# A change to a kernel

A Trainium2 kernel in raw Bass. Each change is traced through the code before it is run; then its result is given, and at the end why.

## The inputs

From the reference program:

~~~python
D_MODEL = 2048
BATCH = 1
SEQ = 256
DEPTH = 1
DN_HEADS = 16
DN_DK = 128
DN_DV = 128
DN_CONV = 4
DN_CHUNK = 64
DN_QK = DN_HEADS * DN_DK
DN_V = DN_HEADS * DN_DV
DA_HEADS = 16
DA_HEAD_DIM = 64
DA_V_DIM = 2 * DA_HEAD_DIM
DA_QK = DA_HEADS * 2 * DA_HEAD_DIM
DA_V = DA_HEADS * DA_V_DIM
Q_BLOCK = 128
D_FF = -(-8 * D_MODEL // (3 * 256)) * 256
DEEPNORM_ALPHA = (2 * DEPTH) ** 0.25
DEEPNORM_BETA = (8 * DEPTH) ** -0.25
LN_EPS = 1e-5
RMS_EPS = 1e-6
IN_SIZES = (DN_QK, DN_QK, DN_V, DN_V, DN_HEADS, DN_HEADS, DA_QK, DA_QK, DA_V, D_MODEL, D_MODEL)
D_IN = sum(IN_SIZES)
kernel_name = 'hybrid_gdn_diffattn_alibi_deepnorm'
_drawn_inputs = setup_inputs
def setup_inputs(seed: int = 0) -> dict:
    key = jax.random.key(seed)
    ks = jax.random.split(key, 16)
    f32 = jnp.float32
    bounds = _partition_bounds()
    def dense(k, shape, fan_in, gain=1.0):
        return jax.random.normal(k, shape, f32) * (gain * fan_in ** -0.5)
    col_scale = np.ones((D_IN,), np.float32)
    col_scale[bounds[2]:bounds[3]] = DEEPNORM_BETA
    col_scale[bounds[8]:bounds[9]] = DEEPNORM_BETA
    x = jax.random.normal(ks[0], (BATCH, SEQ, D_MODEL), f32)
    w_in = dense(ks[1], (DEPTH, D_MODEL, D_IN), D_MODEL) * jnp.asarray(col_scale)
    conv_w = dense(ks[2], (DEPTH, DN_CONV, 2 * DN_QK + DN_V), DN_CONV)
    a_log = jnp.log(jax.random.uniform(ks[3], (DEPTH, DN_HEADS), f32, 1.0, 16.0))
    dt = jnp.exp(jax.random.uniform(ks[4], (DEPTH, DN_HEADS), f32, math.log(1e-3), math.log(1e-1)))
    dt_bias = dt + jnp.log(-jnp.expm1(-dt))
    dn_norm_w = 1.0 + 0.02 * jax.random.normal(ks[5], (DEPTH, DN_DV), f32)
    da_lambda = 0.1 * jax.random.normal(ks[6], (DEPTH, 4, DA_HEAD_DIM), f32)
    da_norm_w = 1.0 + 0.02 * jax.random.normal(ks[7], (DEPTH, DA_V_DIM), f32)
    w_branch_a = dense(ks[8], (DEPTH, DN_V, D_MODEL), DN_V, DEEPNORM_BETA)
    w_branch_b = dense(ks[9], (DEPTH, DA_V, D_MODEL), DA_V, DEEPNORM_BETA)
    w_out = dense(ks[10], (DEPTH, D_MODEL, D_MODEL), D_MODEL, DEEPNORM_BETA)
    ln_g = 1.0 + 0.02 * jax.random.normal(ks[11], (DEPTH, 2, D_MODEL), f32)
    ln_b = 0.02 * jax.random.normal(ks[12], (DEPTH, 2, D_MODEL), f32)
    w_gate = dense(ks[13], (DEPTH, D_MODEL, D_FF), D_MODEL, DEEPNORM_BETA)
    w_up = dense(ks[14], (DEPTH, D_MODEL, D_FF), D_MODEL, DEEPNORM_BETA)
    w_down = dense(ks[15], (DEPTH, D_FF, D_MODEL), D_FF, DEEPNORM_BETA)
    return {'x': x, 'w_in': w_in, 'conv_w': conv_w, 'a_log': a_log, 'dt_bias': dt_bias,
            'dn_norm_w': dn_norm_w, 'da_lambda': da_lambda, 'da_norm_w': da_norm_w,
            'w_branch_a': w_branch_a, 'w_branch_b': w_branch_b, 'w_out': w_out,
            'ln_g': ln_g, 'ln_b': ln_b, 'w_gate': w_gate, 'w_up': w_up, 'w_down': w_down}
def setup_inputs(seed=0):
    import zlib
    import numpy as np
    out = dict(_drawn_inputs(seed))
    spreads = {}
    factors = {'a_log': 3.048, 'dn_norm_w': 8.0, 'da_lambda': 3.354, 'da_norm_w': 8.0}
    for name, (base, spread) in spreads.items():
        noise = np.random.default_rng([zlib.crc32(name.encode()), seed]).standard_normal(out[name].shape)
        drawn = base * np.exp(spread * noise) if base else spread * noise
        out[name] = __import__('jax').numpy.asarray(drawn.astype(out[name].dtype))
    for name, factor in factors.items():
        out[name] = (out[name] * factor).astype(out[name].dtype)
    return out
~~~

## The kernel

This version passes the check below. Parts that the changes do not touch are left out, as marked.

~~~python
import math
from contextlib import ExitStack
import numpy as np
import concourse.bass as bass
from concourse import mybir
F32 = mybir.dt.float32
I32 = mybir.dt.int32
F32R = mybir.dt.float32r
ALU = mybir.AluOpType
ACT = mybir.ActivationFunctionType
X = mybir.AxisListType.X
P = 128
D = 2048
SEQ = 256
TOK = SEQ // P
KC = D // P
HEADS = 16
HB = 4
NB = HEADS // HB
CH = 64
SB = 32
CONV = 4
D_FF = -(-8 * D // (3 * 256)) * 256
NG = 512
TK = 2
CONV_SLOTS = [(8, 10), (16, 18), (24, 26)]
DA_TURN = [(21, 23), (27, 29)]
DA_TURN_FIRST = [(10, 12), (18, 20)]
# ... lines 29 to 34 stand in the diff
ROUNDS = 5
TPG = KC // TK
RING = 4
AHEAD = 3
ALPHA = 2.0 ** 0.25
# ... lines 40 to 44 left out
BODY = 4 * TPG
N_DN, N_DA = 0, NB * BODY
N_GB = N_DA + NB * BODY
N_BR = N_GB + BODY
N_OUT = N_BR + 2 * BODY
N_FFN = N_OUT + BODY
N_TILES = N_FFN + 2 * TPG * FG + 4 * (D_FF // P // TK)
# ... lines 52 to 54 left out
for _n, _w in [("ident", P), ("after", P), ("same", P), ("upto", CH), ("eye", CH), ("incl", CH),
# ... lines 56 to 65 left out
SC = {"beta": (0, 8), "g": (8, 16), "eg": (16, 24), "tail": (24, 32)}
# ... lines 67 to 69 left out
def build(nc, xT, xrow, weights, w_ab, consts, early, params, lam_in, ln_in, out):
    ctx = ExitStack()
    def sb(name, shape, dt=F32):
        return ctx.enter_context(nc.sbuf_tensor(name, shape, dt))
    def sem(name):
        return ctx.enter_context(nc.semaphore(name))
    with ctx:
        act_x = sb("act_x", [P, 2, KC, SEQ], F32R)
        act_a = sb("act_a", [P, 2, KC, SEQ], F32R)
# ... lines 79 to 88 left out
        Tc = tmp("Tc", [P, 8, SB])
        TTc = tmp("TTc", [P, 8, SB])
        Pc = tmp("Pc", [P, 8, SB])
        masks = tmp("masks", [P, 7, SB])
# ... lines 93 to 99 left out
        act_b = sb("act_b", [P, 2, KC, SEQ], F32R)
        gates = sb("gates", [P, 2, TOK, D])
        y = gates[:, 0]
        lnp = gates[:, 1]
        raw = sb("raw", [P, RING, TK, NG])
        whi = sb("whi", [P, RING, TK, NG], F32R)
        wlo = sb("wlo", [P, RING, TK, NG], F32R)
        cst = sb("cst", [P, NCONST])
        par = sb("par", [P, NPARAM])
        scal = sb("scal", [P, NB, NSC])
        cur = sb("cur", [P, NSC])
        cw = sb("cw", [P, 3, HB, CONV])
        sm = sb("sm", [P, 72])
        dsm = sb("dsm", [P, NDS])
        half = sb("half", [P, 8])
        lam = sb("lam", [P, 2])
        g_all = sb("g_all", [P, TOK * HEADS])
        pz = sb("pz", [P, 4, TOK * HEADS])
        lnst = sb("lnst", [P, TOK, 4, 6])
        lnmv = sb("lnmv", [P, TOK, 2])
        hraw = sb("hraw", [P, TOK, NG])
# ... lines 121 to 128 stand in the diff
        def c(name):
            a, b = CONST[name]
            return cst[:, a:b]
        def s_(name):
# ... lines 133 to 137 left out
        C8 = [b[:, 0:8 * SB].rearrange("p (h d) -> p h d", h=8) for b in B]
# ... lines 139 to 152 left out
        w_ab2 = act_a[:, 0, 0:4, :].rearrange("p a b -> p (a b)").rearrange("p (k c) -> p k c", c=4 * HEADS)
# ... lines 154 to 160 left out
        def stay(i):
            return [flat(act_b[:, f, 4 * i:4 * i + 4, :]).rearrange("p (k n) -> p k n", k=TK) for f in range(2)]
# ... lines 163 to 187 left out
        once = """pe_passed pe_ab pe_abT act_ab2 dve_ab2 act_abT dve_two pe_sc0 act_pro dve_pro dve_sc0 act_tot dve_lam act_lam
            dve_x1 pe_x1T act_x1T dve_x1T pe_y act_var act_sig act_xn pro_chain ln_chain""".split()
        counted = """pe_conv dve_conv act_silu dve_cw act_tap
            dve_rows pe_dt act_decay pe_ktok act_sqk dve_ktail pe_kk dve_at dve_t act_tt pe_p dve_p pe_t
            pe_p21 act_p21 pe_x21 act_x21 pe_v dve_v pe_kq dve_qk
# ... lines 193 to 199 stand in the diff
                self.eng, self.sem, self.base, self.n = eng, sm_, base, 0
            def __call__(self, ins):
                self.n += 1
                ins.then_inc(self.sem, 1)
                self.eng.wait_ge(self.sem, self.base + self.n)
        def hi(buf, k, n, t0=0, t1=SEQ):
            return buf[:, 0, bass.ds(k, n), t0:t1]
        def lo(buf, k, n, t0=0, t1=SEQ):
            return buf[:, 1, bass.ds(k, n), t0:t1]
        def ffn_walk(eng, up, down):
            n, g, cnt = N_FFN, 4 * NB + 2 + NB + 2, NB
            up(n, g, cnt, None)
            with eng.Fori(1, 4) as f:
                up(n + 2 * TPG * f, g + f, cnt + f, (act_x, 4 * (f - 1)))
            up(n + 2 * TPG * 4, g + 4, cnt + 4, (act_x, 12))
            n, g, cnt = n + 2 * TPG * 5, g + 5, cnt + 5
            down(0, n, g, TPG, act_x, cnt, (act_b, 0))
            n, g = n + 4 * TPG, g + 2
            up(n, g, cnt, None)
            with eng.Fori(1, 3) as f:
                up(n + 2 * TPG * f, g + f, cnt + f, (act_b, 4 * f))
            up(n + 2 * TPG * 3, g + 3, cnt + 3, (act_b, 12))
            n, g, cnt = n + 2 * TPG * 4, g + 4, cnt + 4
            down(1, n, g, TPG, act_b, cnt, (act_x, 0))
            n, g = n + 4 * TPG, g + 2
            up(n, g, cnt, None)
            up(n + 2 * TPG, g + 1, cnt + 1, (act_x, 4))
            n, g, cnt = n + 4 * TPG, g + 2, cnt + 2
            down(2, n, g, 2 * (FG - 8), act_x, cnt, (act_x, 8))
        block = ctx.enter_context(nc.Block())
        @block.sync
        def _(sp):
# ... lines 232 to 261 left out
            sp.wait_ge(N["dve_oT2"], 1 + HEADS)
            for g in range(2):
                sp.dma_start(xres[g], xrow[g]).then_inc(xres_full[g], 16)
            for i in range(6):
                later(out_m + i)
                if i == 1:
                    sp.wait_ge(N["dve_m"], 1 + NB)
# ... lines 269 to 275 left out
            at = out_m + 6
# ... lines 277 to 287 left out
        def _(pe):
# ... lines 289 to 320 left out
            def prologue(s):
# ... lines 322 to 341 left out
                if s == 8:
                    pe.wait_ge(N["dve_pro"], 1)
                    mm(B[2][:, 0:32], c("same"), g_all[:, :])
                    mm(B[2][:, 32:64], c("after"), g_all[:, :]).then_inc(N["pe_sc0"], 1)
# ... lines 346 to 500 left out
            def da_turn(j, which, half, e, first):
# ... lines 502 to 504 left out
                pe.wait_ge(N["dve_oT2"], 1 + HB * j - (1 if which == 0 and not first else 0))
                for i in range(2):
                    for t in range(TOK):
                        h = 2 * half + i
                        last = nc.tensor.transpose(B[0][:, i * SEQ + t * P:i * SEQ + (t + 1) * P],
                                                   hraw[:, t, h * P:(h + 1) * P], ident)
                last.then_inc(N["pe_qkT"], 1)
            def da_mix(j, s, turning):
                for h, s0 in enumerate(HEAD_SLOTS):
# ... lines 514 to 523 left out
                    if s == s0 + 4:
# ... lines 525 to 527 left out
                        for i in range(3):
                            last = nc.tensor.transpose(B[3][:, i * P:(i + 1) * P], pr[:, 0, i * P:(i + 1) * P], ident)
                        last.then_inc(N["pe_pT"], 1)
                    if s == s0 + 5:
                        pe.wait_ge(N["act_pT"], 1 + HB * j + h + 1)
                        mm(B[3][:, 0:P], pT[:, 0:P], vda[:, 0, h * P:(h + 1) * P])
                        mm(B[3][:, P:2 * P], pT[:, P:2 * P], vda[:, 0, h * P:(h + 1) * P], True, False)
                        mm(B[3][:, P:2 * P], pT[:, 2 * P:3 * P], vda[:, 1, h * P:(h + 1) * P], False, True
                           ).then_inc(N["pe_pv"], 1)
                    if s == s0 + 7:
                        if h == HB - 1 and turning:
                            pe.wait_ge(N["act_qkT"], 1 + 4 * (j + 1) + 2)
                        pe.wait_ge(N["dve_oh2"], 1 + HB * j + h + 1)
                        pe.wait_ge(N["dve_oT2"], 1 + HB * j + h)
                        pe.wait_ge(N["dve_oT"], 1 + 2 * NB)
# ... lines 543 to 549 stand in the diff
                    for i in range(4):
                        last = nc.tensor.transpose(B4[t][:, i, :], hraw[:, t, i * P:(i + 1) * P], ident)
                last.then_inc(N["pe_mT"], 1)
            def body(n, g, a, mixes=(), before=None):
                for i in range(4):
# ... lines 555 to 566 left out
            body(0, 0, act_x, [prologue, lambda s: dn_conv(0, s), lambda s: dn_build(0, s)], x_ready)
            with pe.Fori(1, NB) as j:
                body(j * BODY, 2 * j, act_x, [lambda s: dn_scan(j - 1, s), lambda s: dn_conv(j, s),
# ... lines 570 to 575 left out
            body(N_DA, 2 * NB, act_x, [lambda s: dn_scan(NB - 1, s, True), lambda s: da_turns(0, s, True)])
            with pe.Fori(1, NB) as j:
                body(N_DA + j * BODY, 2 * NB + 2 * j, act_x,
                     [lambda s: da_mix(j - 1, s, True), lambda s: da_turns(j, s, False)])
            body(N_GB, 4 * NB, act_x, [lambda s: da_mix(NB - 1, s, False)])
            def first_up(n, g):
                pe.wait_ge(evac[0], g)
                for t in range(TOK):
                    for f in range(TPG):
                        if f % 2 == 0:
                            pe.wait_ge(N["dve_x1T"], 4 * t + f // 2 + 1)
                        end = half_tile(n + f, ffn_at(f), act_a, TK * f, 0, t, f == 0, f == TPG - 1)
                        if t == 0 and f == 1:
                            turn_x1(0, 3)
                        if t == 0 and f >= 4:
# ... lines 591 to 610 stand in the diff
            def turn_x1(t, cq):
                i = 4 * t + cq
                pe.wait_ge(N["dve_x1"], i + 1)
                if i >= 4:
# ... lines 615 to 619 left out
            for i in range(4):
                pe.wait_ge(evac[i % 2], g0 + NB + i // 2)
                if i < 3:
                    for q in range(TPG):
                        s = i * TPG + q
# ... lines 625 to 631 stand in the diff
                        end = half_tile(m + q, out_at(q), act_x, TK * q, 1, 0, q == 0, q == TPG - 1)
                    end.then_inc(N["pe_y"], 1)
                    for o in range(TPG):
                        q = (o + RING) % TPG
                        half_tile(m + q, out_at(q), act_x, TK * q, 1, 1, o == 0, o == TPG - 1).then_inc(tile_used, 1)
# ... lines 637 to 644 stand in the diff
                    pe.wait_ge(evac[i % 2], g + i // 2)
                    if piece == 2 and i == 3:
                        for t in range(TOK):
                            for q in range(tiles):
                                s = 3 * tiles + q
                                end = half_tile(n + s, end_at(s), buf, TK * q, 1, t, q == 0, q == tiles - 1)
                                if t == 1:
                                    end.then_inc(tile_used, 1)
                                elif q == tiles - 1:
                                    end.then_inc(N["pe_y"], 1)
                        continue
                    for q in range(tiles):
# ... lines 657 to 664 stand in the diff
            def copy(o, i, scale=1.0):
                return nc.scalar.activation(o, i, ACT.Copy, scale=scale)
            def split(n, s):
                if isinstance(n, int) and n + s + AHEAD >= N_TILES:
                    return
                rounds, r = divmod(s + AHEAD, RING)
                act.wait_ge(raw_full[r], (16 // RING) * n + 16 * (rounds + 1))
                act.wait_ge(tile_used, n + s)
                copy(whi[:, r], raw[:, r]).then_inc(hi_done, 1)
            def split_to(m, used, at):
                act.wait_ge(raw_full[m % RING], 16 * (m // RING + 1))
                act.wait_ge(tile_used, used)
                copy(at[0], raw[:, m % RING]).then_inc(hi_done, 1)
            def x_in(i):
                a, b = XP[i]
                act.wait_ge(xt_full[i], 16)
                copy(act_x[:, 0, a:b, :], xt(a, b)).then_inc(x_hi, 1)
            def w_in(i):
                if i < HALVED:
                    act.wait_ge(half_full[i], 16)
                    copy(whi[:, i, 0], raw[:, i, 0]).then_inc(first_hi, 1)
                    act.wait_ge(raw_full[i], 16)
                    copy(whi[:, i, 1], raw[:, i, 1]).then_inc(hi_done, 1)
                else:
                    act.wait_ge(raw_full[i], 16)
                    copy(whi[:, i], raw[:, i]).then_inc(hi_done, 1)
# ... lines 691 to 696 left out
            copy(w_ab2[:, :, 0:2 * HEADS], w_first).then_inc(N["act_ab2"], 1)
            def prologue(s):
                if s == 4:
                    act.wait_ge(N["pe_ab"], 1)
                    copy(oh[0:4 * HEADS, :, :], B[0][0:4 * HEADS, 0:SEQ].rearrange("p (t d) -> p t d", t=TOK)
# ... lines 702 to 753 left out
            def dn_build(j, s):
# ... lines 755 to 775 left out
                if s == 27:
                    act.wait_ge(N["pe_p21"], 1 + j + 1)
                    copy(Pm[CH:P], B8[1][CH:P]).then_inc(N["act_p21"], 1)
                if s == 28:
                    act.wait_ge(N["pe_x21"], 1 + j + 1)
                    copy(TTf[0:CH, :, CH:P], B8[2][0:CH], -1.0).then_inc(N["act_x21"], 1)
            def dn_scan(j, s, alone=False):
                if s == 1:
                    act.wait_ge(N["pe_so"], 1 + 2 * j + 1)
                    copy(S[:, :, :], B4[2]).then_inc(N["act_s"], 1)
                    act.wait_ge(N["pe_so"], 1 + 2 * j + 2)
                    copy(od[:, 0], B4[3]).then_inc(N["act_o0"], 1)
# ... lines 788 to 794 left out
                if s - 1 in OT_SLOTS:
                    t = OT_SLOTS.index(s - 1)
                    act.wait_ge(N["pe_oT"], 1 + 2 * j + t + 1)
                    copy(hi(act_a, HB * j, HB, t * P, (t + 1) * P), B4[2 + t if alone else 0]).then_inc(N["act_oT"], 1)
# ... lines 799 to 834 left out
            def da_mix(j, s):
                for h, s0 in enumerate(HEAD_SLOTS):
                    if s == s0 + 1:
                        act.wait_ge(N["dve_mx"], 1 + HB * j + h + 1)
                        for r, (a, b) in enumerate([(0, P), (P, 3 * P)]):
                            for m in range(2):
                                i = 2 * r + m
                                last = nc.scalar.activation(pr[:, m, a:b], pr[:, m, a:b], ACT.Exp,
                                                            bias=sm[:, 28 + i:29 + i], accum_out=sm[:, 32 + i:33 + i])
                        last.then_inc(N["act_exp"], 1)
                for h, s0 in enumerate(HEAD_SLOTS):
                    if s == s0 + 4:
                        act.wait_ge(N["pe_pT"], 1 + HB * j + h + 1)
                        act.wait_ge(N["pe_pv"], 1 + HB * j + h)
                        copy(pT[:, :], B[3][:, 0:3 * P]).then_inc(N["act_pT"], 1)
                    if s == s0 + 5:
                        act.wait_ge(N["pe_pv"], 1 + HB * j + h + 1)
                        for t in range(TOK):
                            last = nc.scalar.activation(pr[:, 1, t * P:(t + 1) * P], B[3][:, t * P:(t + 1) * P],
                                                        ACT.Square, accum_out=sm[:, 40 + t:41 + t])
                        last.then_inc(N["act_oss"], 1)
                    if s == s0 + 7:
                        act.wait_ge(N["pe_oT2"], 1 + HB * j + h + 1)
                        copy(hi(act_b, HB * j + h, 1), B[0][:, 0:SEQ].unsqueeze(1)).then_inc(N["act_oT2"], 1)
# ... lines 859 to 866 left out
            def gates_late(s):
                if 24 <= s < 30:
                    a, i = divmod(s - 24, 4)
                    if s == 24:
                        act.wait_ge(evac[0], 4 * NB + 2)
                        act.wait_ge(evac[1], 4 * NB + 1)
# ... lines 873 to 891 stand in the diff
                nc.scalar.activation(yv, yv, ACT.Identity, bias=sm[:, 60 + t:61 + t], scale=sm[:, 58 + t:59 + t]
                                     ).then_inc(N["act_xn"], 1)
            def split_x1(t, cq):
                i = 4 * t + cq
                act.wait_ge(N["pe_x1T"], i + 1)
                copy(act_a[:, 0, 4 * cq:4 * cq + 4, t * P:(t + 1) * P], B4[i % 4]).then_inc(N["act_x1T"], 1)
            def split_ffn(f):
                split_to(N_FFN + f, N_FFN + f - TPG + 1, ffn_at(f))
# ... lines 900 to 906 stand in the diff
            split_ffn(1)
            for cq in range(4):
                normalize(0, 0, cq)
            for f in range(2, 6):
# ... lines 911 to 920 left out
            for f in range(8, 12):
                split_ffn(f)
            def up(n, g, cnt, place):
                first = isinstance(n, int) and n == N_FFN
# ... lines 925 to 932 stand in the diff
                        for t in range(TOK):
                            last = nc.scalar.activation(vda[:, t, :], pg[0][t][:, :], ACT.Silu)
                        last.then_inc(evac[0], 1)
            def down(piece, n, g, tiles, buf, cnt, place):
                for s in range(4 * tiles):
                    if piece < 2:
# ... lines 939 to 946 stand in the diff
                    normalize(1, t, cq)
        @block.gpsimd
        def _(pool):
            G = nc.gpsimd
            ch = Chain(pool, N["pool_chain"], 1)
# ... lines 952 to 961 left out
            for j in range(NB + 1):
                if j > 0:
                    pool.wait_ge(N["dve_qs"], 1 + j)
                    root(d_("rs"), d_("qs")).then_inc(N["pool_rs"], 1)
                if j < NB:
                    pool.wait_ge(N["dve_ss"], 1 + j + 1)
                    ch(root(d_("rk"), d_("ss")))
                    G.tensor_tensor(d_("rinv"), d_("rk"), d_("ss"), ALU.mult).then_inc(N["pool_rinv"], 1)
        @block.vector
        def _(dve):
            V = nc.vector
            def tt(o, a, b, op):
                return V.tensor_tensor(o, a, b, op)
            def ts(o, a, s1, op0, s2=None, op1=None):
                if op1 is None:
                    return V.tensor_scalar(o, a, s1, None, op0)
                return V.tensor_scalar(o, a, s1, s2, op0, op1)
            def stt(o, a, s, b, op0, op1):
                return V.scalar_tensor_tensor(out=o, in0=a, scalar=s, in1=b, op0=op0, op1=op1)
# ... lines 981 to 989 left out
            def split(n, s):
                if isinstance(n, int) and n + s + AHEAD >= N_TILES:
                    return
                r = (s + AHEAD) % RING
                dve.wait_ge(hi_done, n + s + AHEAD + 1)
                dve.wait_ge(tile_used, n + s)
                tt(wlo[:, r], raw[:, r], whi[:, r], ALU.subtract).then_inc(lo_done, 1)
            def split_to(m, used, at):
                dve.wait_ge(hi_done, m + 1)
                dve.wait_ge(tile_used, used)
                tt(at[1], raw[:, m % RING], at[0], ALU.subtract).then_inc(lo_done, 1)
            pro = Chain(dve, N["pro_chain"])
            V.memset(warm, 0.0).then_inc(zeros, 1)
            V.memset(T[:, :, :], 0.0)
            def x_in(i):
                a, b = XP[i]
                dve.wait_ge(x_hi, i + 1)
                tt(act_x[:, 1, a:b, :], xt(a, b), act_x[:, 0, a:b, :], ALU.subtract).then_inc(x_lo, 1)
            def w_in(i):
                if i < HALVED:
                    dve.wait_ge(first_hi, i + 1)
                    tt(wlo[:, i, 0], raw[:, i, 0], whi[:, i, 0], ALU.subtract).then_inc(first_lo, 1)
                    dve.wait_ge(hi_done, i + 1)
                    tt(wlo[:, i, 1], raw[:, i, 1], whi[:, i, 1], ALU.subtract).then_inc(lo_done, 1)
                else:
                    dve.wait_ge(hi_done, i + 1)
                    tt(wlo[:, i], raw[:, i], whi[:, i], ALU.subtract).then_inc(lo_done, 1)
# ... lines 1017 to 1024 left out
            def prologue(s):
# ... lines 1026 to 1049 left out
                if s == 6:
# ... lines 1051 to 1062 left out
                    for t in range(TOK):
                        a = slice(t * HEADS, (t + 1) * HEADS)
                        pro(stt(g_all[:, a], e[:, a], -1.0, pz[:, 3, 0:HEADS], ALU.mult, ALU.mult))
                        g0 = SC["g"][0] + 4 * t
                        pro(V.tensor_copy(scal[:, :, g0:g0 + 4], g_all[:, a].rearrange("p (j h) -> p j h", h=HB)))
                    dve.wait_ge(N["act_lam"], 3)
                    ts(lam[:, 0:1], lam[:, 0:1], lam[:, 1:2], ALU.subtract, LAMBDA_INIT, ALU.add).then_inc(N["dve_pro"], 1)
                if s == 9:
                    dve.wait_ge(N["act_tot"], 1)
            def dn_conv(j, s):
# ... lines 1073 to 1078 left out
                for kind, slots in enumerate(CONV_SLOTS):
# ... lines 1080 to 1084 left out
                    for back in range(1, CONV):
                        for i in range(2):
# ... lines 1087 to 1089 left out
                            ins = stt(dst, B[0][:, i * SEQ:(i + 1) * SEQ - back], w, dst, ALU.mult, ALU.add)
                        if back == CONV - 1:
                            ins.then_inc(N["dve_conv"], 1)
                        else:
                            link(ins)
            def dn_build(j, s, ch):
# ... lines 1096 to 1099 left out
                if s == 13:
# ... lines 1101 to 1106 left out
                    seed(d_("rk"), d_("ss")).then_inc(N["dve_ss"], 1)
# ... lines 1108 to 1115 left out
                if s == 16:
# ... lines 1117 to 1122 left out
                    V.transpose(flat(Tc[:, :, :]), flat(TTc[:, :, :])).then_inc(N["dve_t"], 1)
                if 17 <= s < 17 + 2 * ROUNDS:
                    r, odd = divmod(s - 17, 2)
                    if not odd:
# ... lines 1127 to 1129 left out
                        else:
                            V.tensor_copy(Pc[:, :, :], C8[1]).then_inc(N["dve_p"], 1)
                    else:
                        dve.wait_ge(N["pe_t"], 1 + ROUNDS * j + r + 1)
                        if r < ROUNDS - 1:
                            ch(tt(TTc[:, :, :], TTc[:, :, :], C8[2], ALU.subtract))
                            V.transpose(flat(Tc[:, :, :]), flat(TTc[:, :, :])).then_inc(N["dve_t"], 1)
                        else:
                            for q in (0, 2):
                                a, b = (slice((q + o) * SB, (q + o + 1) * SB) for o in range(2))
                                ins = ts(TTf[a, :, b], C8[2][a], -1.0, ALU.mult)
                            ch(ins)
                            V.transpose(T[SB:CH, :, 0:SB], TTf[0:SB, :, SB:CH]).then_inc(N["dve_t"], 1)
                if s == 25:
                    ch(tt(decm[:, :, :], decm[:, :, :], rep(c("same"), 8), ALU.mult))
                if s in (20, 22):
                    t = (s - 20) // 2
                    dve.wait_ge(N["pe_v"], 1 + 2 * j + t + 1)
                    if t == 0:
                        dve.wait_ge(N["pool_rinv"], 1 + j + 1)
# ... lines 1150 to 1155 left out
            def dn_scan(j, s, ch, alone=False):
# ... lines 1157 to 1173 left out
                if s == 6:
# ... lines 1175 to 1181 left out
                    seed(d_("rs"), d_("qs")).then_inc(N["dve_qs"], 1)
                if s == 10:
                    dve.wait_ge(N["pool_rs"], 1 + j + 1)
# ... lines 1185 to 1187 left out
                if s - 1 in OT_SLOTS:
                    t = OT_SLOTS.index(s - 1)
                    dve.wait_ge(N["act_oT"], 1 + 2 * j + t + 1)
                    tt(lo(act_a, HB * j, HB, t * P, (t + 1) * P), B4[2 + t if alone else 0],
                       hi(act_a, HB * j, HB, t * P, (t + 1) * P), ALU.subtract).then_inc(N["dve_oT"], 1)
# ... lines 1193 to 1209 left out
            def da_mix(j, s, ch):
# ... lines 1211 to 1214 left out
                for h, s0 in enumerate(HEAD_SLOTS):
                    if s == s0:
                        dve.wait_ge(N["pe_s"], 1 + HB * j + h + 1)
                        dve.wait_ge(N["act_oss"], 1 + HB * j + h)
                        for m in range(2):
                            ins = stt(pr[:, m, :], c("negdist"), sm[:, 44 + h:45 + h], B[1 + m][:, 0:3 * P],
                                      ALU.mult, ALU.add)
                        ins.then_inc(N["dve_s1"], 1)
                        dve.wait_ge(N["dve_s1"], 1 + HB * j + h + 1)
                        V.tensor_reduce(sm[:, 24:26], pr[:, :, 0:P], X, ALU.max)
                        ch(V.tensor_reduce(sm[:, 26:28], pr[:, :, P:3 * P], X, ALU.max))
                        ts(sm[:, 28:32], sm[:, 24:28], -1.0, ALU.mult).then_inc(N["dve_mx"], 1)
                    if s == s0 + 2:
                        dve.wait_ge(N["act_exp"], 1 + HB * j + h + 1)
                        ch(V.reciprocal(sm[:, 36:40], sm[:, 32:36]))
                        ch(ts(sm[:, 37:40:2], sm[:, 37:40:2], lam[:, 0:1], ALU.mult))
                        for r, (a, b) in enumerate([(0, P), (P, 3 * P)]):
                            ins = ts(pr[:, 1, a:b], pr[:, 1, a:b], sm[:, 37 + 2 * r:38 + 2 * r], ALU.mult)
                        ch(ins)
                        for r, (a, b) in enumerate([(0, P), (P, 3 * P)]):
                            ins = stt(pr[:, 0, a:b], pr[:, 0, a:b], sm[:, 36 + 2 * r:37 + 2 * r], pr[:, 1, a:b],
                                      ALU.mult, ALU.subtract)
                        ins.then_inc(N["dve_pd"], 1)
                    if s == s0 + 5:
# ... lines 1239 to 1242 left out
                        ch(tt(oh[:, :, :], B[3][:, 0:SEQ].rearrange("p (t d) -> p t d", t=TOK), bc(sm[:, 48:50], P),
# ... lines 1244 to 1246 left out
                    if s == s0 + 7:
                        dve.wait_ge(N["act_oT2"], 1 + HB * j + h + 1)
                        tt(lo(act_b, HB * j + h, 1), B[0][:, 0:SEQ].unsqueeze(1), hi(act_b, HB * j + h, 1), ALU.subtract
                           ).then_inc(N["dve_oT2"], 1)
            body(N_DA, [chained("scan_chain", SCAN_LINKS * (NB - 1), dn_scan, NB - 1, SCAN_LINKS,
                                alone=True)])
            with dve.Fori(1, NB) as j:
                body(N_DA + BODY * j, [chained("da_chain", DA_LINKS * (j - 1), da_mix, j - 1, DA_LINKS)])
            body(N_GB, [chained("da_chain", DA_LINKS * (NB - 1), da_mix, NB - 1, DA_LINKS)])
            def turn_rows(cnt, place):
                buf, k = place
                for t in range(TOK):
# ... lines 1259 to 1273 stand in the diff
                    if s == 2 * TPG - 1:
                        dve.wait_ge(tile_used, n + s + 1)
                        for t in range(TOK):
                            ins = tt(vda[:, t, :], pg[1][t][:, :], gates[:, 1, t, bass.ds(NG * j, NG)], ALU.mult)
                        ins.then_inc(evac[1], 1)
                        dve.wait_ge(evac[1], 4 * NB + 2 + j + 1)
                        tt(hraw[:, :, :], hraw[:, :, :], vda[:, :, :], ALU.add).then_inc(N["dve_m"], 1)
            dve.wait_ge(N["act_sig"], 6)
            branch(N_BR, 0, False)
            with dve.Fori(1, NB) as j:
                branch(N_BR + 2 * TPG * j, j, True)
            for g in range(3):
                for q in range(TPG):
                    s = g * TPG + q
                    if s < 2 * TPG + 5:
                        split(N_OUT, s)
                    else:
                        split_to(N_OUT + s + AHEAD, N_OUT + s, out_at(s - 2 * TPG - 5))
                    if s == 1:
                        turn_rows(NB - 1, (act_x, 4 * (NB - 1)))
# ... lines 1294 to 1298 left out
                for t in range(TOK):
                    ins = stt(y[:, t, g * NG:(g + 1) * NG], xres[g % 2][:, t, :], ALPHA, pg[g % 2][t][:, :],
                              ALU.mult, ALU.add)
                ins.then_inc(evac[g % 2], 1)
                dve.wait_ge(evac[g % 2], 4 * NB + 2 + NB + g // 2 + 1)
                for t in range(TOK):
                    ins = V.bn_stats(lnst[:, t, g, :], y[:, t, g * NG:(g + 1) * NG])
                ins.then_inc(xres_used, 1)
            lnc = Chain(dve, N["ln_chain"])
            def moments(t):
                lnc(V.bn_aggr(lnmv[:, t, :], lnst[:, t, :, :].rearrange("p g s -> p (g s)")))
# ... lines 1310 to 1318 left out
            def split_x1(t, cq):
                i = 4 * t + cq
                dve.wait_ge(N["act_x1T"], i + 1)
                tt(act_a[:, 1, 4 * cq:4 * cq + 4, t * P:(t + 1) * P], B4[i % 4],
                   act_a[:, 0, 4 * cq:4 * cq + 4, t * P:(t + 1) * P], ALU.subtract).then_inc(N["dve_x1T"], 1)
            def split_ffn(f):
                split_to(N_FFN + f, N_FFN + f - TPG + 1, ffn_at(f))
            def last_group(t):
                yv = y[:, t, 3 * NG:4 * NG]
                ins = stt(yv, xres[1][:, t, :], ALPHA, pg[1][t][:, :], ALU.mult, ALU.add)
                if t == 1:
                    ins.then_inc(evac[1], 1)
                    dve.wait_ge(evac[1], 4 * NB + 2 + NB + 2)
                else:
                    lnc(ins)
                lnc(V.bn_stats(lnst[:, t, 3, :], yv))
# ... lines 1335 to 1353 left out
            dve.wait_ge(tile_used, N_FFN)
# ... lines 1355 to 1363 left out
                split_x1(1, cq)
            for f in range(8, 12):
                split_ffn(f)
            def up(n, g, cnt, place):
# ... lines 1368 to 1378 stand in the diff
                dve.wait_ge(N["dve_m"], 1 + cnt + 1)
                dve.sem_inc(evac[1], 1)
            def down_half(piece, n, g, i, tiles, cnt, place):
# ... lines 1382 to 1389 stand in the diff
                        ins = stt(yv, yv, ALPHA if piece == 0 else 1.0, pg[e][t][:, :], ALU.mult, ALU.add)
                    ins.then_inc(evac[e], 1)
            def down_last(n, g, tiles, cnt, place):
                for i in range(4):
                    for q in range(tiles):
                        s = i * tiles + q
                        if i < 3:
                            split_to(n + s + AHEAD, n + s, end_at(s + AHEAD))
                        if s == 1:
                            turn_rows(cnt - 1, place)
                    if i == 2:
                        for s in range(3 * tiles, 4 * tiles - AHEAD):
                            split_to(n + s + AHEAD, n + 3 * tiles, end_at(s + AHEAD))
                    if i < 3:
                        dve.wait_ge(tile_used, n + (i + 1) * tiles)
                    for t in range(TOK):
                        if i == 3 and t == 0:
                            dve.wait_ge(N["pe_y"], 2)
                        if i == 3 and t == 1:
                            dve.wait_ge(tile_used, n + 4 * tiles)
                        yv = y[:, t, i * NG:(i + 1) * NG]
                        ins = stt(yv, yv, 1.0, pg[i % 2][t][:, :], ALU.mult, ALU.add)
                        if i < 3 and t == 1:
                            ins.then_inc(evac[i % 2], 1)
                            dve.wait_ge(evac[i % 2], g + i // 2 + 1)
                        else:
                            lnc(ins)
                        if i == 3:
                            lnc(V.bn_stats(lnst[:, t, i, :], yv))
# ... lines 1419 to 1422 left out
                    if i < 3:
                        for t in range(TOK):
                            ins = V.bn_stats(lnst[:, t, i, :], y[:, t, i * NG:(i + 1) * NG])
                        lnc(ins)
# ... lines 1427 to 1464 left out
def kernel(**inputs):
# ... lines 1466 to 1471 left out
    at = {"q": 0, "k": qkv, "v": 2 * qkv, "z": 3 * qkv}
# ... lines 1473 to 1523 left out
~~~

## The check

Each version is built for the chip and then run in the instruction-level simulator with its race detector on. The run must end, and the outputs must be finite and agree with the reference within bounds. A version can fail by a data race, a semaphore race, a deadlock, NaN or inf, wrong values, a read of memory that it has not written, or a refusal by the build. The simulator fills memory that was never written with NaN and refuses most reads of bytes that still belong to an earlier tile.

## Change 1, to the kernel above

~~~diff
--- before.py
+++ after.py
@@ -29,6 +29,8 @@
 HEAD_SLOTS = [0, 6, 12, 18]
 CONV_LINKS, BUILD_LINKS, SCAN_LINKS, DA_LINKS = 12, 14, 7, 65
 OT_SLOTS = (12, 14)
+TURN = range(1, 7)
+TURN_HI = 8
 XP = [(0, 2), (2, 4), (4, 8), (8, 12), (12, 16)]
 HALVED = 2
 WARM = 5
@@ -121,8 +123,10 @@
         qT = sb("qT", [P, HB, SEQ])
         kT = sb("kT", [P, HB, SEQ])
         vda = sb("vda", [P, TOK, NG])
-        pr = sb("pr", [P, 2, 3 * P])
-        pT = sb("pT", [P, 3 * P])
+        soft = sb("soft", [P, 9 * P])
+        pr = soft[:, 0:6 * P].rearrange("p (m n) -> p m n", m=2)
+        pT = soft[:, 6 * P:9 * P]
+        turned = soft[:, 0:4 * SEQ].rearrange("p (c s) -> p c s", c=4)
         oh = sb("oh", [P, TOK, P])
         pg = [[ctx.enter_context(nc.psum_tensor(f"pg{a}{t}", [P, NG], F32)) for t in range(TOK)] for a in range(2)]
         B = [ctx.enter_context(nc.psum_tensor(f"B{i}", [P, NG], F32)) for i in range(4)]
@@ -193,7 +197,7 @@
             pe_z dve_vn pe_so act_s act_o0 pe_ks dve_r pe_o1 dve_o1 pe_qtok act_osq act_sqq
             dve_oh pe_oT act_oT dve_oT
             pe_qkT act_qkT pe_s dve_s1 dve_mx act_exp dve_pd pe_pT act_pT pe_pv act_oss dve_oh2 pe_oT2
-            act_oT2 dve_oT2 dve_m pe_mT act_mT dve_mT dve_qs pool_rs dve_ss pool_rinv pool_chain conv_chain build_chain scan_chain da_chain""".split()
+            act_oT2 dve_oT2 dve_m pe_mT dve_turn act_mT dve_mT dve_qs pool_rs dve_ss pool_rinv pool_chain conv_chain build_chain scan_chain da_chain""".split()
         N = {n: sem(n) for n in once + counted}
         class Chain:
             def __init__(self, eng, sm_, base=0):
@@ -543,7 +547,7 @@
                         for t in range(TOK):
                             last = nc.tensor.transpose(B[0][:, t * P:(t + 1) * P], oh[:, t, :], ident)
                         last.then_inc(N["pe_oT2"], 1)
-            def turn_rows(cnt):
+            def turn_rows(cnt, n):
                 pe.wait_ge(N["dve_m"], 1 + cnt + 1)
                 pe.wait_ge(N["dve_mT"], 1 + cnt)
                 for t in range(TOK):
@@ -591,20 +595,18 @@
                             turn_x1(1, f - 4)
                         if t == 1:
                             end.then_inc(tile_used, 1)
-            def pair_of_groups(n, g, regs, after, x1=False):
+            def pair_of_groups(n, g, regs, x1=False):
                 if x1:
                     first_up(n, g)
                 for i in range(1 if x1 else 0, 2):
                     pe.wait_ge(evac[i], g)
                     for q in range(TPG):
                         gemm_tile(n + i * TPG + q, q, regs[i], TK * q, i, q == TPG - 1)
-                        if i == 0 and q == 1 and after:
-                            after()
             pe.wait_ge(N["dve_oT2"], 1 + HEADS)
             g0 = 4 * NB + 2
-            pair_of_groups(N_BR, g0, (act_a, act_b), None)
+            pair_of_groups(N_BR, g0, (act_a, act_b))
             with pe.Fori(1, NB) as j:
-                pair_of_groups(N_BR + 2 * TPG * j, g0 + j, (act_a, act_b), lambda: turn_rows(j - 1))
+                pair_of_groups(N_BR + 2 * TPG * j, g0 + j, (act_a, act_b))
             def merged_ready(s):
                 if s in (0, TPG - 2):
                     pe.wait_ge(N["dve_mT"], 1 + NB - (s == 0))
@@ -625,7 +627,7 @@
                         merged_ready(s)
                         gemm_tile(N_OUT + s, s, act_x, TK * q, i % 2, q == TPG - 1)
                         if s == 1:
-                            turn_rows(NB - 1)
+                            turn_rows(NB - 1, 0)
                 else:
                     m = N_OUT + 3 * TPG
                     for q in range(TPG):
@@ -637,8 +639,7 @@
                         if o >= 5:
                             turn_x1(0, o - 5)
             def up(n, g, cnt, place):
-                pair_of_groups(n, g, (act_a, act_a), (lambda: turn_rows(cnt - 1)) if place else None,
-                               isinstance(n, int) and n == N_FFN)
+                pair_of_groups(n, g, (act_a, act_a), isinstance(n, int) and n == N_FFN)
             def down(piece, n, g, tiles, buf, cnt, place):
                 pe.wait_ge(N["dve_mT"], 1 + cnt - 1)
                 for i in range(4):
@@ -657,8 +658,8 @@
                         if piece == 2 and i == 0 and q == tiles - 2:
                             pe.wait_ge(N["dve_mT"], 1 + cnt)
                         gemm_tile(n + tiles * i + q, tiles * i + q, buf, TK * q, i % 2, q == tiles - 1)
-                        if i == 0 and q == 1:
-                            turn_rows(cnt - 1)
+                        if piece == 2 and i == 0 and q == 1:
+                            turn_rows(cnt - 1, 1)
             ffn_walk(pe, up, down)
         @block.scalar
         def _(act):
@@ -873,19 +874,22 @@
                     g = gates[:, a, :, NG * i:NG * i + NG]
                     nc.scalar.activation(g, g, ACT.Sigmoid).then_inc(N["act_sig"], 1)
             body(N_GB, gb_evac, [lambda s: da_mix(NB - 1, s), gates_late])
-            def turn_rows(cnt, place):
+            def turn_rows(n, place):
                 buf, k = place
-                act.wait_ge(N["pe_mT"], 1 + cnt + 1)
+                act.wait_ge(N["pe_mT"], 1 + n + 1)
                 for t in range(TOK):
                     copy(hi(buf, k, 4, t * P, (t + 1) * P), B4[t]).then_inc(N["act_mT"], 1)
+            def split_turned(n, place):
+                act.wait_ge(N["dve_turn"], 1 + n + 1)
+                copy(hi(*place, 4), turned).then_inc(N["act_mT"], 2)
             def pair_of_groups(n, after):
                 for s in range(2 * TPG):
                     split(n, s)
-                    if s == 1 and after:
+                    if s == TURN_HI and after:
                         after()
             pair_of_groups(N_BR, None)
             with act.Fori(1, NB) as j:
-                pair_of_groups(N_BR + 2 * TPG * j, lambda: turn_rows(j - 1, (act_x, 4 * (j - 1))))
+                pair_of_groups(N_BR + 2 * TPG * j, lambda: split_turned(j - 1, (act_x, 4 * (j - 1))))
             def normalize(i, t, cq):
                 act.wait_ge(N["act_var"], TOK * i + t + 1)
                 yv = y[:, t, cq * NG:(cq + 1) * NG]
@@ -900,7 +904,7 @@
             for s in range(2 * TPG + 5):
                 split(N_OUT, s)
                 if s == 1:
-                    turn_rows(NB - 1, (act_x, 4 * (NB - 1)))
+                    turn_rows(0, (act_x, 4 * (NB - 1)))
             for q in range(TPG):
                 split_to(N_OUT + 3 * TPG + q, N_OUT + min(2 * TPG + 5 + q, 3 * TPG), out_at(q))
             split_ffn(0)
@@ -925,8 +929,8 @@
                 for s in range(TPG - 1 if first else 0, 2 * TPG):
                     if not first or s > TPG:
                         split(n, s)
-                    if s == 1 and place:
-                        turn_rows(cnt - 1, place)
+                    if s == TURN_HI and place:
+                        split_turned(cnt - 2, place)
                     if s == TPG - 1:
                         act.wait_ge(tile_used, n + TPG)
                         act.wait_ge(N["dve_m"], 1 + cnt)
@@ -939,8 +943,10 @@
                         split(n, s)
                     elif s + AHEAD < 4 * tiles:
                         split_to(n + s + AHEAD, n + min(s, 3 * tiles), end_at(s + AHEAD))
-                    if s == 1:
-                        turn_rows(cnt - 1, place)
+                    if piece < 2 and s == TURN_HI:
+                        split_turned(cnt - 2, place)
+                    if piece == 2 and s == 1:
+                        turn_rows(1, place)
             ffn_walk(act, up, down)
             for t in range(TOK):
                 for cq in range(4):
@@ -1259,15 +1265,32 @@
                     dve.wait_ge(N["act_mT"], 1 + 2 * cnt + t + 1)
                     ins = tt(lo(buf, k, 4, t * P, (t + 1) * P), B4[t], hi(buf, k, 4, t * P, (t + 1) * P), ALU.subtract)
                 ins.then_inc(N["dve_mT"], 1)
-            def branch(n, j, turned):
+            blocks_in = hraw[:, :, :].rearrange("p t (c b x) -> p t c b x", c=4, x=SB)
+            blocks_out = turned.rearrange("p c (t a x) -> p t c a x", t=TOK, x=SB)
+            def turn_blocks(cnt, s, place):
+                if s == TURN[0]:
+                    dve.wait_ge(N["dve_m"], 1 + cnt + 1)
+                    dve.wait_ge(N["act_mT"], 1 + 2 * cnt)
+                if s in TURN:
+                    at = 3 * (s - TURN[0])
+                    for i in range(at, min(at + 3, 16)):
+                        a, b = divmod(i, 4)
+                        ins = V.transpose(blocks_out[b * SB:(b + 1) * SB, :, :, a, :],
+                                          blocks_in[a * SB:(a + 1) * SB, :, :, b, :])
+                    if s == TURN[-1]:
+                        ins.then_inc(N["dve_turn"], 1)
+                if s == TURN_HI + 1:
+                    dve.wait_ge(N["act_mT"], 1 + 2 * cnt + 2)
+                    tt(lo(*place, 4), turned, hi(*place, 4), ALU.subtract).then_inc(N["dve_mT"], 1)
+            def branch(n, j, turn):
                 for s in range(2 * TPG):
                     split(n, s)
-                    if s == 1 and turned:
-                        turn_rows(j - 1, (act_x, 4 * (j - 1)))
+                    if turn:
+                        turn_blocks(j - 1, s, (act_x, 4 * (j - 1)))
                     if s == TPG - 1:
                         dve.wait_ge(tile_used, n + s + 1)
                         dve.wait_ge(N["pe_qkT"], 1 + 4 * NB)
-                        dve.wait_ge(N["pe_mT"], 1 + j)
+                        dve.wait_ge(N["dve_turn"], 1 + j)
                         for t in range(TOK):
                             ins = tt(hraw[:, t, :], pg[0][t][:, :], gates[:, 0, t, bass.ds(NG * j, NG)], ALU.mult)
                         ins.then_inc(evac[0], 1)
@@ -1368,11 +1391,12 @@
                 first = isinstance(n, int) and n == N_FFN
                 for s in range(TPG + 1 if first else 0, 2 * TPG):
                     split(n, s)
-                    if s == 1 and place:
-                        turn_rows(cnt - 1, place)
+                    if place:
+                        turn_blocks(cnt - 1, s, place)
                 dve.wait_ge(tile_used, n + 2 * TPG)
                 dve.wait_ge(evac[0], g + 1)
-                dve.wait_ge(N["pe_mT"], 1 + cnt)
+                dve.wait_ge(N["pe_mT"], 1 + 1)
+                dve.wait_ge(N["dve_turn"], cnt)
                 for t in range(TOK):
                     ins = tt(hraw[:, t, :], pg[1][t][:, :], vda[:, t, :], ALU.mult)
                 ins.then_inc(N["dve_m"], 1)
@@ -1382,8 +1406,8 @@
                 for e in range(2):
                     for q in range(tiles):
                         split(n + 2 * tiles * i, e * tiles + q)
-                        if i == e == 0 and q == 1:
-                            turn_rows(cnt - 1, place)
+                        if i == 0:
+                            turn_blocks(cnt - 1, e * tiles + q, place)
                     dve.wait_ge(tile_used, n + 2 * tiles * i + (e + 1) * tiles)
                     for t in range(TOK):
                         yv = y[:, t, (2 * i + e) * NG:(2 * i + e + 1) * NG]
~~~

### Trace

1. The hunks, in order.
- Constants: `TURN = range(1, 7)`, `TURN_HI = 8`.
- `pr`, `pT` become views of `soft`; new view `turned` over columns 0:1024, overlapping both.
- New counted semaphore `dve_turn`.
- PE `turn_rows` gains an unused `n`; PE drops it in the branch loop, `up` and `down` pieces 0, 1; keeps it at N_OUT (`cnt` 3) and piece 2. Touches `pe_mT`, `dve_m`, `dve_mT`, B4.
- ACT: `turn_rows` waits on `pe_mT` by `n`; new `split_turned` copies `turned` to `hi`, `act_mT` += 2, at slot 8.
- DVE: new `turn_blocks` (16 transposes `hraw` to `turned`, then `lo`); `branch` and `up` wait on `dve_turn`; `down_half` calls `turn_blocks`.

2. Numbers. KC=16, TPG=8, NB=4, D_FF=5632. 5632/512=11 matches the 5+4+2 `up` calls of `ffn_walk`, so FG=11 and piece 2 has `tiles`=6. Counted semaphores start at 1, as the `1 + ...` waits imply; the preset lines are left out. Turn index c: 0,1,2 in the branch loop, 3 at N_OUT, 4..13 in the FFN, 14 in piece 2. FFN: `up` cnt=4 has no place, cnt=5..8 turn 4..7, `down(0)` cnt=9 turns 8, `up` 9 none, 10..12 turn 9..11, `down(1)` cnt=13 turns 12, `up` 13 none, `up` 14 turns 13, `down(2)` cnt=15 turns 14.

3. `dve_turn`. After c=0,1,2 it reads 2,3,4; c=3 adds nothing; after c=4..13 it reads c+1.
- ACT branch: `1 + n + 1` with n=j-1=c gives c+2: 2,3,4, matching.
- ACT FFN: n=cnt-2, c=cnt-1, wait is cnt = c+1: cnt=5 waits 5, cnt=9 waits 9, cnt=14 waits 14, matching.
- DVE `branch` at s=7: `1 + j` is 1 for j=0, and 4 for j=3 after its own s=6 increment, so the transposes finish reading `hraw` before it is rewritten.
- DVE `up`: waits `cnt`. cnt=4 needs 4; cnt=9 needs 9, given by turn 8 in `down_half`; cnt=13 needs 13 from turn 12. Each wait equals the latest value.

4. `act_mT`, `dve_mT`, `pe_mT`. Every turn still adds 2 to `act_mT`, so it reads 1+2(c+1) after turn c. The s=1 wait `1 + 2 * cnt` means ACT has read `turned` for c-1; the s=9 wait `1 + 2 * cnt + 2` is the +2 step of turn c. For c=3, `turn_rows` waits 8 and 9, from 7 by single steps. `dve_mT` gains 1 per turn. `pe_mT` reads 2 after N_OUT and 3 after piece 2; ACT waits 2 and 3, and DVE `up` waits 2, which covers the PE read of `hraw` at c=3.

5. Can the new transposes overwrite `turned` while the previous `lo` subtract still reads it? That `tt` sits at s=9 of the previous group on DVE, and the s=1 waits name `dve_m` and `act_mT`, not `dve_mT`. In `branch`, the `dve_m` increment comes from a later DVE instruction of the same FIFO queue, and the s=1 wait is on its completion; `up` is the same. For `up` 14 (turn 13), turn 12's subtract precedes `up` 13's `dve_m` increment, which gives 15, the value waited for. The hazard is closed by `dve.wait_ge(N["dve_m"], 1 + cnt + 1)`.

6. The subtract reading `turned`: ACT waited on `dve_turn`, carried by the last of the 16 transposes, then DVE waits on `act_mT`, so the read follows through that chain.

7. Alias with `pr`/`pT`. The last users, engine by engine, are PE's `mm` on `pT`, ACT's Square writing `pr[:, 1]`, DVE's `da_mix`. The first write of `turned` is in branch j=1, after `dve_m` = 2, which follows `tile_used` from N_BR tiles; PE starts these after `dve_oT2` ≥ 17, itself behind `act_oT2` and `pe_oT2` of the last head. All attention users are earlier. Size: 9·128 columns equals the old 6·128+3·128.

8. Waits removed from PE with `turn_rows`: `dve_m` ≥ cnt+2 and `dve_mT` ≥ 1+cnt. What did they order?
- PE's read of `hraw` and write of B4: gone with the transposes.
- PE reading turned data: `merged_ready(0)` waits `dve_mT` ≥ 4 (turns 0..2), s=6 waits 5. Unchanged and still right.
- `down`: the entry wait is `1 + cnt - 1`, that is turns up to cnt-2. Turn cnt-1 is the one made during this `down`.

9. Does `down` piece 0 or 1 read the turn made during it? Piece 0 reads `act_x` chunks 0..15, written by turns 4..7 to `(act_x, 0..12)`; wait 9 covers turns 0..7; turn 8 goes to `(act_b, 0)`. Piece 1 reads `act_b`: turn 8 at 0, turns 9,10,11 at 4,8,12; wait 13 covers through 11; turn 12 goes to `(act_x, 0)`. Piece 2 reads `act_x` 0..11: turns 12, 13 by wait 15, turn 14 by the `q == tiles - 2` wait of 16. No read precedes its write.

10. Writes of `hi`/`lo` against PE's earlier reads. Turn 8 writes `act_b`, last read in the branch stage or as `stay` tiles; ACT's `split(n, 8)` waits `tile_used` ≥ n+8 first, later than the old slot 1. Turn 4 writes `act_x` 0..3 after N_OUT is long consumed. Turn 12 writes `act_x` after piece 0, by the same `tile_used` wait. `ffn_at`, `out_at`, `end_at` are left out.

11. `vda` and `hraw`. ACT's Silu still waits `dve_m` ≥ 1+cnt itself. In `branch` the `hraw` write at s=7 follows `dve_turn`; the add at s=15 waits `evac[1]`.

12. Deadlock? ACT at s=8 needs DVE s=6, which needs `hi_done` from ACT s≤6 and `tile_used` n+6. DVE s=9 needs ACT s=8. In `branch` PE tile n+8 needs its split from s=5 and `evac[1]` of the previous group. PE's entry wait in `down(0)` needs turn 7's subtract at s=9 of the previous `up`, which depends on nothing later. In `down_half`, `e * tiles + q` spans 0..15 for i=0, so slots 1..6 and 9 all occur; ACT's s=8 occurs once in 0..31. No cycle forms.

13. Values. i runs 0-2, ..., 12-14, 15: all 16 pairs. Input block: tokens a·32.., columns c·128+b·32..; output: partitions b·32.., free c·256+t·128+a·32... So `turned[f, c, token]` = `hraw[token, t, c·128+f]`, the layout of `hi(buf, k, 4)` = [P,4,256]. Both views iterate (t, c, x) with shape [32,2,4,32].

14. Legality. SBUF to SBUF fp32, 32 partitions, starts at multiples of 32. The Trainium skill, "VectorE: DVE Perf Modes", gives the DVE transpose as independent 32×32 blocks, and restricts start quadrants for two SBUF inputs; these have one input, and the subtract's inputs both start at partition 0. Each operand has three free dims; the output's (t: 128, c: 256, x: 1) stay inside the row, as "SBUF — State Buffer" requires. Whether the builder accepts a four-dimensional transpose operand, the Trainium skill does not say; the printed transposes use `flat(...)` or three dimensions.

15. Weighing. Counts agree, the layout is right and each removed wait has been replaced or lost its purpose. The riskiest new access is the transposes overwriting `turned`, closed against ACT by `dve.wait_ge(N["act_mT"], 1 + 2 * cnt)` and against DVE by the `dve_m` wait. The remaining risk is a refusal of the four-dimensional operand, which no printed line establishes. The forecast is a pass.

Verdict before the run: it passes the check (chance of passing: 66 in 100).

### Result

The version passed the check. It also gave the right result on a Trainium2 chip.

## Why change 1 passed

A near version failed with a data race:

~~~text
RaceCondition: Single-core race (core 0)
WRITE(hraw) without proper synchronization with prior op READ(hraw) which is DVE instruction #1152, but this WRITE is only synchronized with DVE instructions through #1151.
Prior Instruction I-12705 : DVE StreamTranspose out=[dt.float32@soft_set+36928:[[1152, 32], [128, 2], [256, 4], [1, 32]]] in=[dt.float32@hraw_set+65568:[[1024, 32], [128, 8], [1, 32]]] 
Current Instruction I-12729 : DVE TensorTensor out=[dt.float32@hraw_set:[[1024, 128], [1, 512]]] in=[dt.float32@pg00_set:[[512, 128], [1, 512]], dt.float32@gates_set:R[DVE_tmp_12734][[8192, 128], [1, 512]]] op=AluOpType.mult 
~~~

From that version to this one:

~~~diff
--- before.py
+++ after.py
@@ -1291,4 +1291,5 @@
                         dve.wait_ge(tile_used, n + s + 1)
                         dve.wait_ge(N["pe_qkT"], 1 + 4 * NB)
+                        dve.wait_ge(N["dve_turn"], 1 + j)
                         for t in range(TOK):
                             ins = tt(hraw[:, t, :], pg[0][t][:, :], gates[:, 0, t, bass.ds(NG * j, NG)], ALU.mult)
@@ -1396,4 +1397,5 @@
                 dve.wait_ge(evac[0], g + 1)
                 dve.wait_ge(N["pe_mT"], 1 + 1)
+                dve.wait_ge(N["dve_turn"], cnt)
                 for t in range(TOK):
                     ins = tt(hraw[:, t, :], pg[1][t][:, :], vda[:, t, :], ALU.mult)
~~~

The place most open to a break is the rewrite of `hraw`. The change moves its reader from PE to DVE: 16 `V.transpose` calls read `blocks_in` in slots 1 to 6. In `branch`, slot 7 then writes `tt(hraw[:, t, :], pg[0][t][:, :], gates[...], ALU.mult)` on the same engine. In the earlier kernel `dve.wait_ge(N["pe_mT"], 1 + j)` protected that write from PE's read.

The message gives the rule that a DVE write does not count as ordered after a DVE read by queue order; a wait or an explicit drain orders it. Without the wait, I-12729 (the multiply from `pg00_set` and `gates_set`, so `branch`) is synchronized through #1151, while the reader I-12705 is #1152. Its output lies in partitions 32 to 63 from column 64 (36928 = 32·1152 + 64 gives b=1, a=2; its input 65568 = 64·1024 + 32 agrees), so it is i=9, the first transpose of slot 4.

`dve.wait_ge(N["dve_turn"], 1 + j)` closes this. The last transpose carries the increment, and turns 0, 1, 2 leave 2, 3, 4, the values waited for at j = 1, 2, 3. The Trainium skill, "VectorE: DVE Perf Modes", measures stale data for a same-engine read after a write; this write-after-read on a chip is not run.

The trace in hindsight. Step 3 decided it: it recounted `dve_turn` (2, 3, 4 for j = 1, 2, 3) and tied the wait `1 + j` to the transposes finishing their read of `hraw`, the pair that the near version's message names. Steps 2 and 3 rested on left-out lines for the start value 1 of the counted semaphores, and step 10 on the left-out `ffn_at`, `out_at` and `end_at`. The result settles step 14's doubt: the four-dimensional transpose operands built, and the chip gave the right result.

To carry over. When a buffer's reader moves from another engine onto the engine that later rewrites it, check that the rewrite waits on a semaphore carried by the last reading instruction or by a later compute instruction of that engine, or on another engine's increment issued after that engine had waited for one of these (the chain of step 6), or comes after an explicit drain; otherwise the old cross-engine wait no longer covers it, and the race detector does not accept the queue order of two DVE instructions. Recount that semaphore per trip, including trips that add nothing.
